# A change to a kernel

A Trainium2 kernel in Tile. Each change is traced through the code before it is run; then its result is given, and at the end why.

## The inputs

From the reference program:

~~~python
D_MODEL = 1024
BATCH = 1
SEQ = 1024
DEPTH = 2
CHUNK = 64
LEFT_CHUNKS = 8
BAND_CHUNKS = LEFT_CHUNKS + 1
BAND = BAND_CHUNKS * CHUNK
HEAD_DIM = 64
MIX_WIDTH = D_MODEL
RWKV_WIDTH = MIX_WIDTH // 2
ATT_WIDTH = MIX_WIDTH - RWKV_WIDTH
RWKV_HEADS = RWKV_WIDTH // HEAD_DIM
ATT_HEADS = ATT_WIDTH // HEAD_DIM
DECAY_LORA = 64
AAA_LORA = 64
GATE_LORA = 128
RWKV_COLS = 3 * RWKV_WIDTH + DECAY_LORA + AAA_LORA + GATE_LORA
IN_COLS = RWKV_COLS + 3 * ATT_WIDTH
MAX_REL = 2 * CHUNK
CONV_WIDTH = 31
D_FF = 4 * D_MODEL
NORM_EPS = 1e-6
LN_EPS = 1e-5
GN_EPS = 64e-5
kernel_name = "rwkv7_chunkattn_conformer_hybrid"
_drawn_inputs = setup_inputs
def setup_inputs(seed: int = 0) -> dict:
    key = jax.random.key(seed)
    ks = jax.random.split(key, 40)
    nrm = lambda i, shape, scale: jax.random.normal(ks[i], shape, jnp.float32) * scale
    gain = lambda i, n: 1.0 + 0.05 * jax.random.normal(ks[i], (n,), jnp.float32)
    return {
        "x": nrm(0, (BATCH, SEQ, D_MODEL), 1.0),
        "l0_norm_mix": gain(1, D_MODEL),
        "l0_w_in": nrm(2, (D_MODEL, IN_COLS), D_MODEL ** -0.5),
        "l0_shift_mu": jax.random.uniform(ks[3], (RWKV_COLS,), jnp.float32),
        "l0_w0": jax.random.uniform(ks[4], (RWKV_WIDTH,), jnp.float32, -6.0, 1.0),
        "l0_w2": nrm(5, (DECAY_LORA, RWKV_WIDTH), DECAY_LORA ** -0.5),
        "l0_a0": nrm(6, (RWKV_WIDTH,), 0.1),
        "l0_a2": nrm(7, (AAA_LORA, RWKV_WIDTH), AAA_LORA ** -0.5),
        "l0_g2": nrm(8, (GATE_LORA, RWKV_WIDTH), GATE_LORA ** -0.5),
        "l0_k_k": 0.85 + nrm(9, (RWKV_WIDTH,), 0.05),
        "l0_k_a": 1.0 + nrm(10, (RWKV_WIDTH,), 0.05),
        "l0_r_k": nrm(11, (RWKV_WIDTH,), 0.1),
        "l0_lnx_w": gain(12, RWKV_WIDTH),
        "l0_lnx_b": nrm(13, (RWKV_WIDTH,), 0.02),
        "l0_rel_bias": nrm(14, (ATT_HEADS, 2 * MAX_REL + 1), 0.5),
        "l0_w_out": nrm(15, (MIX_WIDTH, D_MODEL), MIX_WIDTH ** -0.5),
        "l0_norm_ffn": gain(16, D_MODEL),
        "l0_ffn_up": nrm(17, (D_MODEL, D_FF), D_MODEL ** -0.5),
        "l0_ffn_down": nrm(18, (D_FF, D_MODEL), D_FF ** -0.5),
        "l1_norm_mix": gain(19, D_MODEL),
        "l1_pw1": nrm(20, (D_MODEL, 2 * D_MODEL), D_MODEL ** -0.5),
        "l1_pw1_b": nrm(21, (2 * D_MODEL,), 0.02),
        "l1_dw": nrm(22, (CONV_WIDTH, D_MODEL), CONV_WIDTH ** -0.5),
        "l1_dw_b": nrm(23, (D_MODEL,), 0.02),
        "l1_ln_w": gain(24, D_MODEL),
        "l1_ln_b": nrm(25, (D_MODEL,), 0.02),
        "l1_pw2": nrm(26, (D_MODEL, D_MODEL), D_MODEL ** -0.5),
        "l1_pw2_b": nrm(27, (D_MODEL,), 0.02),
        "l1_norm_ffn": gain(28, D_MODEL),
        "l1_ffn_up": nrm(29, (D_MODEL, D_FF), D_MODEL ** -0.5),
        "l1_ffn_down": nrm(30, (D_FF, D_MODEL), D_FF ** -0.5),
        "final_norm": gain(31, D_MODEL),
    }
def setup_inputs(seed=0):
    import zlib
    import numpy as np
    out = dict(_drawn_inputs(seed))
    spreads = {}
    factors = {'l0_a0': 3.435,
     'l0_k_k': 2.949,
     'l0_lnx_w': 2.683,
     'l0_lnx_b': 6.647,
     'l1_norm_mix': 8.028,
     'l1_pw1_b': 18.493,
     'l1_dw_b': 15.161,
     'l1_ln_b': 7.519,
     'l1_pw2_b': 5.18,
     'l1_ln_w': 3.009}
    for name, (base, spread) in spreads.items():
        noise = np.random.default_rng([zlib.crc32(name.encode()), seed]).standard_normal(out[name].shape)
        drawn = base * np.exp(spread * noise) if base else spread * noise
        out[name] = __import__('jax').numpy.asarray(drawn.astype(out[name].dtype))
    for name, factor in factors.items():
        out[name] = (out[name] * factor).astype(out[name].dtype)
    return out
~~~

## The kernel

This version passes the check below. Parts that the changes do not touch are left out, as marked.

~~~python
import math
from contextlib import ExitStack, contextmanager, nullcontext
import concourse.bass as bass
import concourse.tile as tile
from concourse import mybir
from concourse._compat import with_exitstack
F32 = mybir.dt.float32
F32R = mybir.dt.float32r
AF = mybir.ActivationFunctionType
ALU = mybir.AluOpType
AX = mybir.AxisListType
P = 128
D = 1024
SEQ = 1024
T = 512
KT = 8
KH = 4
C = 64
RT = 256
NCH = RT // C
RW = 512
DFF = 4096
TAPS = 31
EXTW = 767
KEYS = 640
RING = 768
RWKV_TILES = 14
Q0, K0, V0 = 14, 18, 22
VECS = [
# ... lines 30 to 33 left out
VOFF = {}
# ... lines 35 to 38 left out
NVEC = _o
CONSTS = [("ident", 128), ("bones", 128), ("mask", 128), ("xinit", 128), ("scan1", NCH * (C + 1))]
COFF = {}
# ... lines 42 to 45 left out
NCONST = _o
LINE = 32
RUN = 6, 12, 6
def whole(n):
    return -(-n // LINE) * LINE
@with_exitstack
def encoder_trunk(ctx: ExitStack, tc: tile.TileContext, x, vecs, consts, ext, w2a2, g2, w_in, w_out,
                  up0, dn0, pw1, pw2, up1, dn1, out):
    nc = tc.nc
    PS = bass.MemoryType.PSUM
    cpool = ctx.enter_context(tc.tile_pool(name="cpool", bufs=1))
    xpool = ctx.enter_context(tc.tile_pool(name="xpool", bufs=8))
    spool = ctx.enter_context(tc.tile_pool(name="spool", bufs=8))
    wpool = ctx.enter_context(tc.tile_pool(name="wpool", bufs=2))
    dpool = ctx.enter_context(tc.tile_pool(name="dpool", bufs=2))
    tiny = ctx.enter_context(tc.tile_pool(name="tiny", bufs=1))
    dram = ctx.enter_context(tc.tile_pool(name="dram", bufs=1, space=bass.MemoryType.DRAM))
# ... lines 63 to 67 left out
    def psum(tag):
        return ps[tag].tile([P, T], F32, tag=tag, name=tag)
    @contextmanager
    def banks(**counts):
        with ExitStack() as st:
            for tag, n in counts.items():
                ps[tag] = st.enter_context(tc.tile_pool(name="ps_" + tag, bufs=n, space=PS, reuse_waits="tile"))
            yield
    cst = cpool.tile([P, whole(NCONST)], F32, tag="cst", name="cst")
    nc.scalar.dma_start(cst[:, 0:P], consts[:, 0:P])
    nc.scalar.dma_start(cst[:, P:NCONST], consts[:, P:])
    vec = cpool.tile([P, whole(VOFF["dw"])], F32, tag="vec", name="vec")
    nc.scalar.dma_start(vec[:, 0 : VOFF["dw"]], vecs[:, 0 : VOFF["dw"]])
    def con(name, lo=0, n=None):
        n = dict(CONSTS)[name] if n is None else n
        return cst[:, COFF[name] + lo : COFF[name] + lo + n]
    def v(name, j):
        return vec[:, VOFF[name] + j : VOFF[name] + j + 1]
    ident, bones = con("ident"), con("bones")
    ones = cpool.tile([P, P], F32, tag="ones", name="ones")
    nc.gpsimd.memset(ones[:], 1.0)
    small = cpool.tile([P, LINE], F32, tag="small", name="small")
# ... lines 90 to 96 left out
    OMM = VOFF["dw"]
# ... lines 98 to 102 left out
    offd = cpool.tile([P, 4, 16], F32, tag="offd", name="offd")
# ... lines 104 to 107 left out
    cent = cpool.tile([P, C], F32, tag="cent", name="cent")
    nc.vector.tensor_tensor(out=cent[:], in0=ident[:, 0:C], in1=ident[:, C:P], op=ALU.add)
    nc.vector.tensor_scalar(cent[:], cent[:], -1.0 / C, None, op0=ALU.add)
    sfin = cpool.tile([P, 4, C], F32, tag="sfin", name="sfin")
    nc.gpsimd.memset(sfin[:], 0.0)
    pd = [dram.tile([P, SEQ], F32, tag=f"pd{i}", name=f"pd{i}") for i in range(Q0)]
    vd = dram.tile([SEQ, RW], F32, tag="vd", name="vd")
    ph = {i: dram.tile([P, SEQ], F32, tag=f"ph{i}", name=f"ph{i}") for i in range(Q0, V0)}
    pl = {i: dram.tile([P, SEQ], F32, tag=f"pl{i}", name=f"pl{i}") for i in range(Q0, V0)}
    yd = [dram.tile([P, SEQ], F32, tag=f"yd{i}", name=f"yd{i}") for i in range(KT)]
    xd = [[dram.tile([P, T], F32, tag=f"xd{h}_{i}", name=f"xd{h}_{i}") for i in range(KT)] for h in range(2)]
    level = {"run": 10, "support": 1_000_000, "mixer": 2_000_000, "attn": 3_000_000, "dense": 4_000_000}
    class At:
        def __init__(self, name):
            self.name = name
        def __enter__(self):
            self.save = tc.cur_priority
            tc.cur_priority = level[self.name]
        def __exit__(self, *a):
            level[self.name] = tc.cur_priority
            tc.cur_priority = self.save
    runs = {"n": 0, "size": 1, "head": None}
    def dense(*a, **k):
        lead = runs["n"] % runs["size"] == 0
        with At("dense" if lead else "run"):
            ins = nc.tensor.matmul(*a, **k)
        if lead:
            runs["head"] = ins
        else:
            tc.add_manual_dep(ins.ins, runs["head"].ins.name,
                              mybir.DependencyInfo(mybir.DependencyClass.NoSync, mybir.DependencyReason.DATA),
                              reason="dense steps in runs")
        runs["n"] += 1
    class Visit:
        def __init__(self, ready=None):
            self.last, self.ready = None, ready
        def __call__(self, issue, *a, **k):
            with At("run") if self.last is not None else nullcontext():
                ins = issue(*a, **k)
            if self.last is None and self.ready is not None:
                tc.add_manual_dep(ins.ins, self.ready.ins.name,
                                  mybir.DependencyInfo(mybir.DependencyClass.Sync, mybir.DependencyReason.DATA),
                                  reason="a visit begins when its last bank is free")
            if self.last is not None:
                tc.add_manual_dep(ins.ins, self.last.ins.name,
                                  mybir.DependencyInfo(mybir.DependencyClass.NoSync, mybir.DependencyReason.DATA),
                                  reason="one visit to an array shape")
            self.last = ins
    def run_of(n):
        runs.update(n=0, size=n)
    def boost():
        return At("support")
    def tmp(tag="t1"):
        return dpool.tile([P, T], F32, tag=tag, name=tag)
    def split(src, k, scale=None):
        pool = extra[0] if extra[0] is not None and k < 2 else spool
        hi = pool.tile([P, T], F32R, tag="xh", name="xh")
        lo = pool.tile([P, T], F32R, tag="xl", name="xl")
        if scale is None:
            nc.scalar.copy(hi[:], src)
            nc.vector.tensor_tensor(out=lo[:], in0=src, in1=hi[:].bitcast(F32), op=ALU.subtract)
        else:
            nc.scalar.activation(hi[:], src, AF.Copy, scale=scale)
            nc.vector.scalar_tensor_tensor(out=lo[:], in0=src, scalar=scale, in1=hi[:].bitcast(F32),
                                           op0=ALU.mult, op1=ALU.subtract)
        return hi, lo
    ALL = slice(0, T)
    class Stat:
        def __init__(self, pool=None, pre="", ps=None):
            self.acc, self.pool, self.pre, self.ps, self.r = None, pool or dpool, pre, ps or "d", None
        def add(self, src, cols=ALL):
            if self.acc is None:
                self.acc = self.pool.tile([P, T], F32, tag=self.pre + "acc", name="acc", bufs=1)
                nc.scalar.activation(self.acc[:], src, AF.Square)
            else:
                sq = self.pool.tile([P, T], F32, tag=self.pre + "t2", name="t2")
                nc.scalar.activation(sq[:, cols], src[:, cols], AF.Square)
                nc.vector.tensor_tensor(out=self.acc[:, cols], in0=self.acc[:, cols], in1=sq[:, cols], op=ALU.add)
        def sums(self, eps_col=0):
            q = psum("o" if wide[0] and self.ps == "d" else self.ps)
            with At("dense") if wide[0] else nullcontext():
                for j in range(4):
                    nc.tensor.matmul(q[:, j : j + 1], self.acc[:, j * P : (j + 1) * P], ones[:, 0:1], start=True, stop=True)
            c = tiny.tile([P, 4], F32, tag="rc", name="rc", bufs=4)
            nc.vector.tensor_scalar(c[:], q[:, 0:4], 1.0 / D, kc[:, eps_col : eps_col + 1], op0=ALU.mult, op1=ALU.add)
            nc.vector.reciprocal(out=c[:], in_=c[:])
            nc.scalar.activation(c[:], c[:], AF.Sqrt)
            self.part = q, c
        def spread(self):
            q, c = self.part
            with At("dense") if wide[0] else nullcontext():
                for j in range(4):
                    nc.tensor.transpose(q[:, j * P : (j + 1) * P], c[:, j : j + 1].to_broadcast([P, P]), ident)
            self.r = self.pool.tile([P, T], F32, tag=self.pre + "rstd", name="rstd", bufs=1)
            nc.scalar.copy(self.r[:], q[:])
        def rstd(self, eps_col=0):
            if self.r is None:
                self.sums(eps_col)
                self.spread()
            return self.r
    def weight_part(src, n):
        raw = wpool.tile([P, KH, P], F32, tag="wr", name="wr", bufs=4)
        nc.sync.dma_start(raw[:].rearrange("p a b -> p (a b)").rearrange("p (k n) -> p k n", n=n),
                          src.rearrange("(k p) n -> p k n", p=P))
        hi = wb[0].tile([P, KH, P], F32R, tag="wh", name="wh")
        lo = wb[0].tile([P, KH, P], F32R, tag="wl", name="wl")
        nc.scalar.copy(hi[:], raw[:])
        nc.vector.tensor_tensor(out=lo[:], in0=raw[:], in1=hi[:].bitcast(F32), op=ALU.subtract)
        return hi, lo
    def weights(w, row0, m):
        return [weight_part(w[row0 + k0 * P : row0 + (k0 + KH) * P, P * m : P * m + P], P) for k0 in range(0, KT, KH)]
    SPARE = ["d", "d", "a", "a"]
    def gemm(w, row0, mts, rhs, evac, st=None, first=(), taper=False, after=None, halves=False):
        mts = list(mts)
        step = 2 if wide[0] else 1
# ... lines 223 to 226 left out
        if taper:
            cuts = (slice(0, T // 2), slice(T // 2, T)) if halves else (ALL,)
            units[-1:] = [([m], c) for c in cuts for m in units[-1][0]]
        held, late_m, loaded = [], [], {}
        def tail():
            with boost():
                for m, c in late_m:
                    after(m, c)
            late_m.clear()
        def flush():
            with boost():
                for m, c, q in held:
                    evac(m, q, c)
            held.clear()
        def get(m):
            if m not in loaded:
                loaded[m] = weights(w, row0, m)
            return loaded[m]
        for i, (grp, cols) in enumerate(units):
            with boost():
                ws = [first[i]] if i < len(first) else [get(m) for m in grp]
            qs = [psum(SPARE[i] if first and i < len(SPARE) else "d") for _ in grp]
            for k in range(KT):
                if i == 1 and k == 6 and late is not None:
# ... lines 251 to 274 left out
    IN_ORDER = [12, 13] + [t for j in range(4) for t in (j, 4 + j, 8 + j)] + list(range(14, 22))
    def load_x(h, xrp, out=None):
        raws = [xrp.tile([P, KT * P], F32, tag="xr", name="xr", bufs=4) for _ in range(4)]
        def fetch(lo, hi):
            for t in range(4):
                nc.sync.dma_start(raws[t][:, lo:hi], x[h * T + t * P : h * T + (t + 1) * P, lo:hi])
# ... lines 281 to 291 left out
        for k in range(KT):
            q = psum("w" if k % 2 else "a") if h == 0 else psum("w")
            for t in range(4):
                nc.tensor.transpose(q[:, t * P : (t + 1) * P], raws[t][:, k * P : (k + 1) * P], ident)
            if h == 0:
                rhs.append(split(q[:], k, v("g0", k)))
                xt = xpool.tile([P, T], F32, tag="x", name="x")
                if k % 2:
                    nc.vector.tensor_copy(xt[:], q[:])
                else:
                    nc.scalar.copy(xt[:], q[:])
                xs.append(xt)
            else:
                xt = xrp.tile([P, T], F32, tag="xo", name="xo", bufs=2)
                nc.scalar.copy(xt[:], q[:])
                nc.sync.dma_start(xd[1][k][:], xt[:])
                st.add(xt[:])
# ... lines 309 to 311 left out
    def reload_x(h, lp):
        rhs = []
        with boost():
            for k in range(KT):
                xt = lp.tile([P, T], F32, tag="xo", name="xo", bufs=4)
                nc.sync.dma_start(xt[:], xd[h][k][:])
                rhs.append(split(xt[:], k, v("g0", k)))
        return rhs
    def w_in_gemm(h, rhs, st, first=()):
        def evac(m, q, cols):
# ... lines 322 to 326 left out
            else:
                nc.vector.tensor_tensor(out=s[:], in0=q[:], in1=rstd[:], op=ALU.mult)
            ts = slice(h * T, (h + 1) * T)
            if Q0 <= m < V0:
                hi = tmp("t2")
                nc.scalar.copy(hi[:].bitcast(F32R), s[:])
                nc.vector.tensor_tensor(out=s[:].bitcast(F32R), in0=s[:], in1=hi[:], op=ALU.subtract)
                nc.gpsimd.dma_start(ph[m][:, ts], hi[:])
# ... lines 335 to 339 left out
        run_of(RUN[2])
        qs = [psum(tag) for tag in SPARE]
        for k in range(KT):
            with boost():
# ... lines 344 to 346 left out
            for t, q in enumerate(qs):
                ts = slice(t * P, (t + 1) * P)
                dense(q[:], xh[:, ts], hi, start=(k == 0), stop=False)
                dense(q[:], xl[:, ts], hi, start=False, stop=False)
# ... lines 351 to 356 left out
    def rwkv(h, rp, nbuf):
        keep = {}
        for n, w in (("xdt", C), ("wx", C + 1)):
            t = rp.tile([P, whole(NCH * w)], F32, tag=n, name=n)
            t = keep[n] = t[:, 0 : NCH * w].rearrange("p (c t) -> p c t", t=w)
            nc.gpsimd.memset(t, 0.0)
        for i in range(2):
            t = keep["xt", i] = rp.tile([P, NCH, 2, C], F32, tag=f"xt{i}", name=f"xt{i}")
# ... lines 365 to 383 left out
    def rwkv_block(tb, rp, nbuf, keep):
        t0 = tb * RT
        lora_in = {}
        def e(tag="e", bufs=6):
            return rp.tile([P, RT], F32, tag=tag, name=tag, bufs=bufs)
        def load_p(ct):
            t = rp.tile([P, whole(RT + 1)], F32, tag="pt", name="pt", bufs=2)
            if tb == 0:
                nc.gpsimd.memset(t[:, 0:1], 0.0)
                nc.sync.dma_start(t[:, 1 : RT + 1], pd[ct][:, 0:RT])
            else:
                nc.sync.dma_start(t[:, 0 : RT + 1], pd[ct][:, t0 - 1 : t0 + RT])
            return t
        def mix(ct, dst):
            t = load_p(ct)
            d = e()
            nc.scalar.activation(d[:], t[:, 1 : RT + 1], AF.Copy, scale=vec[:, OMM + ct : OMM + ct + 1])
            nc.vector.scalar_tensor_tensor(out=dst, in0=t[:, 0:RT], scalar=v("mu", ct), in1=d[:],
                                           op0=ALU.mult, op1=ALU.add)
        def bank():
            return psum("w")
        def rbank():
            return bank()[:, 0:RT]
        def vbank():
            return psum("v")[:, 0:RT]
        def cbank():
            return psum("c")
        def head_sums(q, src):
            for b in range(RT // P):
                nc.tensor.matmul(q[:, 2 * b : 2 * b + 2], src[:, b * P : (b + 1) * P], bones[:, 0 : C + 1 : C],
                                 start=True, stop=True)
            return tiny.tile([P, 4], F32, tag="hs", name="hs", bufs=3)
        def head_spread(q, r, wide):
            nc.scalar.copy(wide[:].rearrange("p (h c) -> p h c", c=C), r[:].unsqueeze(2).to_broadcast([P, 4, C]))
            for b in range(RT // P):
                nc.tensor.transpose(q[:, b * P : (b + 1) * P], wide[:, b * P : (b + 1) * P], ident)
        def shared():
# ... lines 421 to 423 left out
            sg = rp.tile([P, RT], F32, tag="sg", name="sg", bufs=2)
# ... lines 425 to 428 left out
            for i, s in enumerate((slice(0, C), slice(C, P))):
                o = slice(C - C * i, P - C * i)
                st = lora_in[i] = rp.tile([P, RT], F32R, tag=f"xl{i}", name=f"xl{i}", bufs=1)
                nc.scalar.copy(st[s, :], xwa[s, :])
                nc.vector.tensor_tensor(out=st[o, :], in0=xwa[s, :], in1=st[s, :].bitcast(F32), op=ALU.subtract)
        def prep(hp, u):
            if not lora_in:
                shared()
                yield
            wx = keep["wx"]
            cs = slice(P * hp, P * hp + P)
            r, k = e(), e()
            mix(hp, r[:])
            mix(4 + hp, k[:])
            vp = rp.tile([P, RT], F32, tag="vp", name="vp", bufs=nbuf - 1)
            mix(8 + hp, vp[:])
            yield
            wps = rbank()
            aps = rbank()
            for i, q in enumerate((wps, aps)):
                nc.tensor.matmul(q, lora[i][:, cs], lora_in[i][:], start=True, stop=False)
                nc.tensor.matmul(q, lora[2 + i][:, cs], lora_in[i][:], start=False, stop=True)
            d3 = lambda a: a.rearrange("p (c t) -> p c t", t=C)
            tw = e()
# ... lines 453 to 456 left out
            dx = rp.tile([P, whole(NCH * (C + 1))], F32, tag="dx", name="dx", bufs=1)
            dx = dx[:, 0 : NCH * (C + 1)].rearrange("p (c t) -> p c t", t=C + 1)
            nc.vector.tensor_tensor_scan(dx.rearrange("p c t -> p (c t)"), wx.rearrange("p c t -> p (c t)"),
                                         con("scan1"), 0.0, ALU.mult, ALU.add)
            dinv = e()
            nc.vector.reciprocal(out=d3(dinv[:]), in_=dx[:, :, 1 : C + 1])
            dc = tiny.tile([P, NCH], F32, tag="dc", name="dc", bufs=3)
            nc.gpsimd.tensor_copy(dc[:], dx[:, :, C])
            yield
            ksq = e()
            nc.scalar.activation(ksq[:], k[:], AF.Square, scale=v("k_k", hp))
            sps = rbank()
            inv = head_sums(sps, ksq)
            nc.scalar.activation(inv[:], sps[:, 0:4], AF.Sqrt)
            nc.vector.tensor_scalar(inv[:], inv[:], 1e-12, None, op0=ALU.max)
            nc.vector.reciprocal(out=inv[:], in_=inv[:])
            yield
            head_spread(sps, inv, e())
            yield
            kkn = e()
            nc.vector.scalar_tensor_tensor(out=kkn[:], in0=k[:], scalar=v("k_k", hp), in1=sps,
                                           op0=ALU.mult, op1=ALU.mult)
            ar = rp.tile([P, NCH, 2 * C], F32, tag="ar", name="ar", bufs=nbuf)
# ... lines 480 to 484 left out
            bk = rp.tile([P, NCH, 2 * C], F32, tag="bk", name="bk", bufs=nbuf - 1)
            for lo, off in ((0, 0), (64, C)):
                s = slice(lo, lo + 64)
                nc.vector.scalar_tensor_tensor(out=bk[s, :, off : off + C], in0=d3(aa[s, :]), scalar=0.5,
                                               in1=d3(kkn[s, :]), op0=ALU.mult, op1=ALU.mult)
            nc.scalar.activation(ta[:], ta[:], AF.Identity, bias=half[:, 12 + hp : 13 + hp],
# ... lines 491 to 493 left out
            for lo, off in ((0, C), (64, 0)):
                s = slice(lo, lo + 64)
                nc.vector.tensor_tensor(out=bk[s, :, off : off + C], in0=d3(kp[s, :]), in1=d3(dinv[s, :]), op=ALU.mult)
            yield
            bon = e()
            nc.vector.scalar_tensor_tensor(out=bon[:], in0=r[:], scalar=v("r_k", hp), in1=kp[:],
                                           op0=ALU.mult, op1=ALU.mult)
            bps = rbank()
            nc.tensor.matmul(bps, bones, bon[:], start=True, stop=True)
            bv = rp.tile([P, RT], F32, tag="bv", name="bv", bufs=nbuf)
            freed = nc.vector.tensor_tensor(out=bv[:], in0=bps, in1=vp[:], op=ALU.mult)
            yield
            g = rp.tile([P, NCH, 2, 2, C], F32, tag="g", name="g", bufs=nbuf)
            mask = con("mask").rearrange("p (k t) -> p k t", k=2).unsqueeze(1).to_broadcast([P, 4, 2, C])
            for q4 in range(NCH // 4):
                mb = [bank(), bank()]
                visit = Visit(freed)
                for j in range(4):
                    c = 4 * q4 + j
                    for hd in range(2):
                        s = slice(64 * hd, 64 * hd + 64)
                        visit(nc.tensor.matmul, mb[hd][:, j * P : (j + 1) * P], bk[s, c, :], ar[s, c, :],
                              start=True, stop=True)
                for hd in range(2):
                    nc.vector.tensor_tensor(out=g[:, 4 * q4 : 4 * q4 + 4, :, hd, :],
                                            in0=mb[hd][:].rearrange("p (j k t) -> p j k t", k=2, t=C),
                                            in1=mask, op=ALU.mult)
            msc = dram.tile([2, 16, 16, 16], F32, tag=f"msc{tb}{hp}", name="msc")
# ... lines 522 to 526 left out
            nb = rp.tile([P, 16 * 16], F32, tag="nb", name="nb", bufs=nbuf - 1)
            m0 = msc[:]
            for hd in range(2):
                nc.sync.dma_start(nb[C * hd : C * hd + C, :],
                                  bass.AP(tensor=m0.tensor, offset=m0.offset + 4096 * hd,
                                          ap=[[0, 4], [256, 16], [1, 256]]))
            u.update(hp=hp, g=g, ar=ar, bk=bk, vp=vp, dc=dc, bv=bv, nb=nb)
        def invert(u):
            hp, g, nb = u["hp"], u["g"], u["nb"]
            xi = rp.tile([P, 4, 16], F32, tag="xi", name="xi", bufs=1)
            x0 = con("xinit").rearrange("p (a b) -> p a b", b=32)
            nc.vector.tensor_tensor(out=xi[:], in0=x0[:, :, 0:16], in1=x0[:, :, 16:32], op=ALU.add)
            pairs = nb[:].rearrange("p (s r two) -> p r two s", two=2, r=8)
            fold = rp.tile([P, 8, 16], F32, tag="pr", name="fold", bufs=1)
            nc.vector.tensor_tensor(out=fold[:], in0=pairs[:, :, 0, :],
                                    in1=nb[:, 1 : 1 + 34 * 7 + 1 : 34].unsqueeze(2).to_broadcast([P, 8, 16]),
                                    op=ALU.mult)
            nc.vector.tensor_tensor(out=pairs[:, :, 1, :], in0=pairs[:, :, 1, :], in1=fold[:], op=ALU.add)
            nc.vector.memset(nb[:, 0 : 16 * 16 : 17], 1.0)
            for r in range(8):
                n = 2 * r + 2
                pr = rp.tile([P, 2, 4, 16], F32, tag="pr", name="pr", bufs=1)
                nc.vector.tensor_tensor(out=pr[:, :, :, 0:n],
                                        in0=pairs[:, r, :, 0:n].unsqueeze(2).to_broadcast([P, 2, 4, n]),
                                        in1=xi[:, :, 0:n].unsqueeze(1).to_broadcast([P, 2, 4, n]), op=ALU.mult)
                nc.vector.tensor_reduce(out=xi[:, :, n - 2 : n].rearrange("p j r -> p r j"), in_=pr[:, :, :, 0:n],
                                        op=ALU.add, axis=AX.X)
                if r == 4:
                    yield
            xsc = dram.tile([2, 16, 16, 16], F32, tag=f"xsc{tb}{hp}", name="xsc")
            x0 = xsc[:]
            for hd in range(2):
                nc.sync.dma_start(bass.AP(tensor=x0.tensor, offset=x0.offset + 4096 * hd,
                                          ap=[[64, 4], [256, 16], [1, 64]]),
                                  xi[C * hd : C * hd + C, :, :].rearrange("p a b -> p (a b)"))
            xd16 = keep["xdt"]
            for hd in range(2):
                for b in range(4):
                    p0 = 64 * hd + 16 * b
                    nc.sync.dma_start(xd16[p0 : p0 + 16, :, 16 * b : 16 * b + 16],
                                      xsc[hd, 4 * b : 4 * b + 4, :, :].rearrange("i j r -> j i r"))
            xn = e("e2", 2)
            nc.vector.transpose(out=xn[:], in_=xd16.rearrange("p c t -> p (c t)"))
            blk = lambda a: a.rearrange("p (c t) -> p c t", t=C)
            hs = [slice(0, C), slice(C, P)]
            tq = vbank()
            for c in range(NCH):
                for hd, s in enumerate(hs):
                    nc.tensor.matmul(tq[s, c * C : c * C + C], g[s, c, 0, hd, :], xn[s, c * C : c * C + C],
                                     start=True, stop=True)
            yield
            at = rp.tile([P, RT], F32, tag="at", name="at", bufs=1)
            nc.vector.tensor_tensor(out=blk(at[:]), in0=blk(tq),
                                    in1=offd[:].rearrange("p a b -> p (a b)").unsqueeze(1).to_broadcast([P, NCH, C]),
                                    op=ALU.mult)
            rhs = xd16
            for i in range(3):
                uq = vbank()
                for c in range(NCH):
                    for s in hs:
                        nc.tensor.matmul(uq[s, c * C : c * C + C], at[s, c * C : c * C + C], rhs[s, c, :],
                                         start=True, stop=True)
                yield
                if i < 2:
                    rhs = blk(e("e2", 2)[:])
                    nc.vector.tensor_tensor(out=rhs, in0=blk(uq), in1=xd16, op=ALU.add)
            xt = u["xt"] = keep["xt", hp % 2]
            for hd, s in enumerate(hs):
                nc.vector.tensor_tensor(out=xt[s, :, hd, :], in0=blk(uq)[s, :, :], in1=xd16[s, :, :], op=ALU.add)
        def stacks(u):
            bk, vp = u["bk"], u["vp"]
            bkt = rp.tile([P, NCH, 2, C], F32, tag="bkt", name="bkt", bufs=nbuf - 1)
            vs = rp.tile([P, 2, 2, NCH, C], F32, tag="vs", name="vs", bufs=nbuf - 1)
            u.update(bkt=bkt, vs=vs)
            tp = psum("v")
            for c in range(NCH):
                nc.tensor.transpose(tp[:, c * P : (c + 1) * P], bk[:, c, :], ident)
            nc.scalar.copy(bkt[:].rearrange("p c h t -> p (c h t)"), tp[:])
            yield
            tp = vbank()
            halves = ((0, slice(0, C), slice(C, P)), (1, slice(C, P), slice(0, C)))
            for c in range(NCH):
                for hd, s, o in halves:
                    nc.tensor.matmul(tp[o, c * C : c * C + C], vp[s, c * C : c * C + C], cent[s, :], start=True, stop=True)
            for hd, s, o in halves:
                nc.scalar.copy(vs[o, :, hd, :, :].rearrange("p k c t -> p k (c t)"),
                               tp[o, :].unsqueeze(1).to_broadcast([C, 2, RT]))
            yield
        def late(u):
            g, ar, hp = u["g"], u["ar"], u["hp"]
            for hd in range(2):
                s = slice(64 * hd, 64 * hd + 64)
                nc.scalar.copy(g[s, :, 0, hd, :], ar[s, :, 0:C])
        def chain(u):
            hp, g, ar, dc, bkt, vs, xt = (u[n] for n in ("hp", "g", "ar", "dc", "bkt", "vs", "xt"))
            uv, sv = vs[:, 0, :, :, :], vs[:, 1, :, :, :]
            hs = [slice(0, 64), slice(64, 128)]
            for hd in range(2):
                nc.vector.tensor_copy(sv[hs[hd], hd, 0, :], sfin[hs[hd], hp, :])
            cb = cbank()
            zp, up, sp = cb[:, 0:P], cb[:, 0:C], cb[:, P : 2 * P]
            own = [slice(0, C), slice(C, P)]
            for c in range(NCH):
                nc.tensor.matmul(zp, g[:, c, 0, :, :].rearrange("p h t -> p (h t)"), sv[:, :, c, :], start=True, stop=True)
                zs = rp.tile([P, C], F32, tag="zs", name="zs", bufs=2)
                nc.vector.tensor_copy(zs[hs[0], :], zp[hs[0], own[0]])
                nc.scalar.copy(zs[hs[1], :], zp[hs[1], own[1]])
                nc.tensor.matmul(up, xt[:, c, :, :].rearrange("p h t -> p (h t)"), zs[:], start=True, stop=True)
                nc.vector.tensor_copy(uv[hs[0], 0, c, :], up[hs[0], :])
                nc.scalar.copy(uv[hs[1], 1, c, :], up[hs[1], :])
                sd = rp.tile([P, C], F32, tag="sd", name="sd", bufs=1)
                for hd in range(2):
                    nc.scalar.activation(sd[hs[hd], :], sv[hs[hd], hd, c, :], AF.Copy, scale=dc[hs[hd], c : c + 1])
                nc.tensor.matmul(sp, bkt[:, c, :, :].rearrange("p h t -> p (h t)"), uv[:, :, c, :], start=True, stop=True)
                for hd in range(2):
                    dst = sv[hs[hd], hd, c + 1, :] if c + 1 < NCH else sfin[hs[hd], hp, :]
                    nc.vector.scalar_tensor_tensor(out=dst, in0=sp[hs[hd], own[hd]], scalar=dc[hs[hd], c : c + 1],
                                                   in1=sd[hs[hd], :], op0=ALU.mult, op1=ALU.add)
                yield
            yp = cb[:, RT : 2 * RT]
            chunks = [(c, slice(c * C, c * C + C)) for c in range(NCH)]
            for c, cc in chunks:
                for hd in range(2):
                    nc.tensor.matmul(yp[hs[hd], cc], sv[hs[hd], hd, c, :], ar[hs[hd], c, C : 2 * C],
                                     start=(c == 0), stop=False)
            for c, cc in chunks:
                for hd in range(2):
                    nc.tensor.matmul(yp[hs[hd], cc], uv[:, hd, c, :], g[:, c, 1, hd, :],
                                     start=False, stop=(c == NCH - 1))
            y = e("e3", 2)
            nc.scalar.copy(y[:], yp)
            yield
            u["y"] = y
        def finish(u):
            hp, yc, bv = u["hp"], u["y"], u["bv"]
            sq = e("e3", 2)
            nc.scalar.activation(sq[:], yc[:], AF.Square)
            vq = vbank()
            rs = head_sums(vq, sq)
            nc.scalar.activation(rs[:], vq[:, 0:4], AF.Sqrt, bias=kc[:, 2:3], scale=1.0 / C)
            nc.vector.reciprocal(out=rs[:], in_=rs[:])
            yield
            head_spread(vq, rs, e("e3", 2))
            nc.vector.scalar_tensor_tensor(out=yc[:], in0=yc[:], scalar=v("lnx_w", hp), in1=vq,
                                           op0=ALU.mult, op1=ALU.mult)
            nc.vector.scalar_tensor_tensor(out=yc[:], in0=yc[:], scalar=v("lnx_b", hp), in1=bv[:],
                                           op0=ALU.add, op1=ALU.add)
            gp = vbank()
            nc.tensor.matmul(gp, g2s[:, P * hp : P * hp + P], lora_in["sg"][:], start=True, stop=True)
            nc.vector.tensor_tensor(out=yc[:], in0=yc[:], in1=gp, op=ALU.mult)
            nc.gpsimd.dma_start(yd[hp][:, t0 : t0 + RT], yc[:])
        def stage2(u):
            yield from stacks(u)
            yield from invert(u)
            late(u)
        def stage3(u):
            yield from chain(u)
            yield from finish(u)
        out = []
        for hp in range(4):
# ... lines 687 to 689 left out
    def attention(h, ap):
        ql = ap.tile([P, 2, P], F32, tag="ql", name="ql")
        nc.gpsimd.memset(ql[C:P, 0, :], 0.0)
        nc.gpsimd.memset(ql[0:C, 1, :], 0.0)
        for hp in range(4):
            kk = ap.tile([P, 2, RING], F32, tag="kk", name="kk", bufs=1)
            heads = lambda a: a.rearrange("(hd p) t -> p hd t", p=C)
            def load_keys(j, n):
                at = slice(j * P % RING, j * P % RING + n * P)
                src = slice(j * P, (j + n) * P)
                for hd, s in enumerate((slice(0, C), slice(C, P))):
                    o = slice(C - C * hd, P - C * hd)
                    nc.sync.dma_start(kk[s, hd, at], ph[K0 + hp][s, src])
                    nc.sync.dma_start(kk[o, hd, at], pl[K0 + hp][s, src])
            vts = {}
            def keys(j):
                vt = ap.tile([P, P], F32, tag="vt", name="vt", bufs=6)
                nc.sync.dma_start(vt[:], vd[j * P : (j + 1) * P, hp * P : (hp + 1) * P])
                vts[j] = vt
            bias = []
            for hd in range(2):
                b = ap.tile([P, KEYS], F32, tag=f"bias{hd}", name=f"bias{hd}")
# ... lines 712 to 717 left out
            for qi in range(4):
                p = 4 * h + qi
                k0 = max(0, p - 4)
                qq = ap.tile([P, 2, P], F32, tag="qq", name="qq", bufs=2)
                for half_ in (slice(0, C), slice(C, P)):
                    nc.sync.dma_start(qq[half_, :, :], heads(ph[Q0 + hp][:, p * P : (p + 1) * P]))
                for hd, s in enumerate((slice(0, C), slice(C, P))):
                    nc.sync.dma_start(ql[s, hd, :], pl[Q0 + hp][s, p * P : (p + 1) * P])
                new = [j for j in range(k0, p + 1) if j not in vts]
# ... lines 727 to 736 left out
                for hd in range(2):
                    pt = ap.tile([P, KEYS], F32, tag="pt", name="pt", bufs=3)
                    st = tiny.tile([P, 8], F32, tag="st", name="st", bufs=4)
                    for i, (lo, hi) in enumerate(cuts):
                        sb = psum("a")
                        at = (k0 * P + lo) % RING
                        ks = slice(at, at + hi - lo)
                        nc.tensor.matmul(sb[:, 0 : hi - lo], qq[:, hd, :].bitcast(F32R), kk[:, hd, ks].bitcast(F32R),
                                         start=True, stop=False)
                        nc.tensor.matmul(sb[:, 0 : hi - lo], ql[:, hd, :].bitcast(F32R), kk[:, hd, ks].bitcast(F32R),
                                         start=False, stop=True)
                        nc.vector.tensor_tensor_reduce(out=pt[:, lo:hi], in0=sb[:, 0 : hi - lo],
                                                       in1=bias[hd][:, b0 + lo : b0 + hi],
# ... lines 750 to 759 left out
                for hd in range(2):
                    pT = ap.tile([P, KEYS], F32, tag="pt", name="pT", bufs=3)
                    for j0 in range(0, nkt, 4):
                        q = psum("a")
                        n = min(4, nkt - j0)
                        for j in range(n):
                            nc.tensor.transpose(q[:, j * P : (j + 1) * P], pr[hd][:, (j0 + j) * P : (j0 + j + 1) * P], ident)
                        nc.scalar.copy(pT[:, j0 * P : (j0 + n) * P], q[:, 0 : n * P])
                    pts.append(pT)
                ob = psum("a")
                visit = Visit()
                for j in reversed(range(nkt)):
                    for hd in (1, 0):
                        cs = slice(hd * C, hd * C + C)
                        visit(nc.tensor.matmul, ob[cs, 0:P], vts[k0 + j][:, cs], pts[hd][:, j * P : (j + 1) * P],
                              start=(j == nkt - 1), stop=(j == 0))
                yo = ap.tile([P, P], F32, tag="yo", name="yo", bufs=1)
                nc.vector.tensor_copy(yo[:], ob[:, 0:P])
                nc.gpsimd.dma_start(yd[4 + hp][:, p * P : (p + 1) * P], yo[:])
    def fetch_x(h):
        xs = []
        for k in range(KT):
            t = xpool.tile([P, T], F32, tag="x", name="x")
            nc.sync.dma_start(t[:], xd[h][k][:])
            xs.append(t)
        return xs
    def stash_x(h, xs):
        for k in range(KT):
            nc.gpsimd.dma_start(xd[h][k][:], xs[k][:])
    def residual_gemm(w, row0, rhs, xs, bias=None, last=None, taper=False, after=None, halves=False):
        def evac(m, q, cols):
            if bias is None:
                nc.vector.tensor_tensor(out=xs[m][:, cols], in0=q[:, cols], in1=xs[m][:, cols], op=ALU.add)
            else:
                nc.vector.scalar_tensor_tensor(out=xs[m][:], in0=q[:], scalar=v(bias, m), in1=xs[m][:],
                                               op0=ALU.add, op1=ALU.add)
            if last is not None:
                last(m, cols)
        gemm(w, row0, range(KT), rhs, evac, taper=taper, after=after, halves=halves)
    def norm_collect(xs, gname):
        st = Stat()
        rhs = [None] * KT
        def last(m, cols):
            if gname is not None:
                rhs[m] = split(xs[m][:], m, v(gname, m))
            st.add(xs[m][:], cols)
        return st, rhs, last
    def mixer_out(h, xs, mp):
        with boost():
            rhs = []
            for k in range(KT):
                t = mp.tile([P, T], F32, tag="mh", name="mh")
                nc.sync.dma_start(t[:], yd[k][:, h * T : (h + 1) * T])
                rhs.append(split(t[:], k))
        st, nrhs, last = norm_collect(xs, "g1")
        residual_gemm(w_out, 0, rhs, xs, last=last)
        return nrhs, st
    def ffn(xs, rhs, rst, up, dn, mp, nxt, out_to=None, late=None):
# ... lines 818 to 823 left out
        def evac(m, q, cols):
            rstd = rst.rstd()
            t = tmp("t1")
            nc.vector.scalar_tensor_tensor(out=t[:], in0=q[:], scalar=0.0, in1=rstd[:], op0=ALU.max, op1=ALU.mult)
            sq = tmp("t2")
            nc.scalar.activation(sq[:], t[:], AF.Square)
            hi = mp.tile([P, T], F32R, tag="mh", name="mh")
            nc.scalar.activation(hi[:], t[:], AF.Square)
            lo = mp.tile([P, T], F32R, tag="ml", name="ml")
            nc.vector.tensor_tensor(out=lo[:], in0=sq[:], in1=hi[:].bitcast(F32), op=ALU.subtract)
            mids[m // KT][m % KT] = (hi, lo)
        done = 0
        for grp in range(groups):
# ... lines 837 to 843 left out
            residual_gemm(dn, grp * D, mids[grp], xs, last=last if end else None, taper=end and nxt is None,
                          after=out_to.add if end and out_to is not None else None,
                          halves=out_to is not None and out_to.final)
        return nrhs, st
    def glu(h, rhs, st, up):
        us = [None] * KT
        hold = {}
        def evac(m, q, cols):
# ... lines 852 to 856 left out
            else:
# ... lines 858 to 861 left out
                u = up.tile([P, T + TAPS - 1], F32, tag="u", name="u", bufs=8)
# ... lines 863 to 870 left out
    def conv(us, up):
        cs = []
        acc = up.tile([P, T], F32, tag="cmean", name="cmean", bufs=1)
        for j in range(KT):
            c = up.tile([P, T], F32, tag="cv", name="cv", bufs=8)
# ... lines 876 to 881 left out
            if j == 0:
                nc.scalar.copy(acc[:], c[:])
            else:
                nc.vector.tensor_tensor(out=acc[:], in0=acc[:], in1=c[:], op=ALU.add)
            cs.append(c)
        return cs, acc
    def conv_norm(cs, acc, up):
        mp = psum("w")
        with At("dense"):
            nc.tensor.matmul(mp[:], ones[:], acc[:], start=True, stop=True)
        st = Stat(up, "c", "w")
        for j in range(KT):
# ... lines 894 to 901 left out
    def pw2_block(cs, xs):
        with boost():
            rhs = [split(cs[k][:], k) for k in range(KT)]
        st, nrhs, last = norm_collect(xs, "g3")
        residual_gemm(pw2, 0, rhs, xs, bias="pw2_b", last=last)
        return nrhs, st
    class Out:
        def __init__(self, h, xs, op, final):
            self.h, self.xs, self.op, self.final, self.st = h, xs, op, final, None
            self.o = [None] * 8
            self.r = tiny.tile([P, 4], F32, tag="orst", name="orst", bufs=2)
        def add(self, m, cols):
            n = tmp("t1")
            nc.scalar.activation(n[:, cols], self.xs[m][:, cols], AF.Copy, scale=v("gf", m))
            q = psum("o")
            c2, j = divmod(m, 4)
            ts = range(cols.start // P, cols.stop // P)
# ... lines 919 to 921 left out
            for t in ts:
                if self.o[4 * c2 + t] is None:
                    self.o[4 * c2 + t] = self.op.tile([P, T + TAPS - 1], F32, tag="u", name="u", bufs=8)
# ... lines 925 to 927 left out
                else:
                    nc.scalar.copy(dst, src)
            if self.final and m == KT - 1:
                self.write(ts)
        def finish(self):
            with boost():
                self.write(range(4))
        def write(self, ts):
            q = psum("o")
            for t in ts:
                with At("dense"):
                    nc.tensor.matmul(q[:, t : t + 1], self.st.acc[:, t * P : (t + 1) * P], ones[:, 0:1], start=True, stop=True)
            w = slice(ts[0], ts[-1] + 1)
            r = self.r
            nc.scalar.activation(r[:, w], q[:, w], AF.Sqrt, bias=kc[:, 0:1], scale=1.0 / D)
            nc.vector.reciprocal(out=r[:, w], in_=r[:, w])
            for c2 in range(2):
                for t in ts:
                    rows = slice(self.h * T + t * P, self.h * T + (t + 1) * P)
                    o = self.o[4 * c2 + t][:, 0:T]
                    if t % 2:
# ... lines 949 to 952 left out
    with banks(d=2, w=2, v=1, c=1, a=2), tc.tile_pool(name="lop", bufs=1) as lop, tc.tile_pool(name="wp1", bufs=4) as wb[0]:
        lora = [lop.tile([P, RW], F32R, tag=f"lora{i}", name=f"lora{i}") for i in range(4)]
        for i in range(2):
            nc.gpsimd.memset(lora[2 + i][C - C * i : P - C * i, :].bitcast(F32), 0.0)
        g2s = lop.tile([P, RW], F32, tag="g2s", name="g2s")
        nc.scalar.dma_start(g2s[:], g2)
        bs = ExitStack()
        bp = bs.enter_context(tc.tile_pool(name="bp", bufs=1, reuse_waits="tile"))
        with tc.tile_pool(name="xrp", bufs=4, reuse_waits="tile") as xrp:
            with boost():
                xa, ra, sa, first = load_x(0, xrp)
                for i, s in enumerate((slice(0, C), slice(C, P))):
                    raw = xrp.tile([P, RW], F32, tag=f"lr{i}", name="lr", bufs=1)
                    for half_ in (slice(0, C), slice(C, P)):
                        nc.scalar.dma_start(raw[half_, :], w2a2[s, :])
                    nc.scalar.copy(lora[i][:], raw[:])
                    nc.vector.tensor_tensor(out=lora[2 + i][s, :], in0=raw[s, :], in1=lora[i][s, :].bitcast(F32), op=ALU.subtract)
            w_in_gemm(0, ra, sa, first)
# ... lines 971 to 973 left out
            es = xrp.tile([8, KT * P], F32, tag="xr", name="es", bufs=4)
            nc.sync.dma_start(es[:, 0:EXTW], ext)
            rows = dram.tile([8, EXTW], F32, tag="rows", name="rows")
            nc.sync.dma_start(rows[:], es[:, 0:EXTW])
            extd = []
            for i in range(8):
                t = dram.tile([P, EXTW + 1], F32, tag=f"ext{i}", name=f"ext{i}")
# ... lines 981 to 983 left out
        with ExitStack() as es:
            rp, ap, lp = (es.enter_context(tc.tile_pool(name=n, bufs=1, reuse_waits="tile")) for n in ("rp", "ap", "lp"))
# ... lines 986 to 991 left out
        with tc.tile_pool(name="mp", bufs=8, reuse_waits="tile") as mp, tc.tile_pool(name="rp2", bufs=1, reuse_waits="tile") as rp, tc.tile_pool(name="ap2", bufs=1, reuse_waits="tile") as ap:
# ... lines 993 to 999 left out
            stash_x(0, xa)
    wide[0] = True
    run_of(1)
    with banks(d=5, w=1, o=2), tc.tile_pool(name="wp2", bufs=8, reuse_waits="tile") as wb[0], tc.tile_pool(name="mp2", bufs=10, reuse_waits="tile") as mp, tc.tile_pool(name="sx", bufs=4, reuse_waits="tile") as extra[0], tc.tile_pool(name="up", bufs=1, reuse_waits="tile") as up:
        dwt = up.tile([P, KT * TAPS], F32, tag="dwt", name="dwt")
        nc.scalar.dma_start(dwt[:], vecs[:, VOFF["dw"] : NVEC])
        halo = up.tile([P, KT, TAPS - 1], F32, tag="halo", name="halo")
# ... lines 1007 to 1026 left out
        r, s = pw2_block(cb, xb)
        ffn(xb, r, s, up1, dn1, mp, None, Out(1, xb, up, True))
        deferred.pop()()
_INS = ["x", "vecs", "consts", "ext", "w2a2", "g2", "w_in", "w_out", "up0", "dn0", "pw1", "pw2", "up1", "dn1"]
_OUTS = [((1024, 1024), "float32")]
# ... lines 1032 to 1067 left out
def kernel(**inputs):
# ... lines 1069 to 1076 left out
    for name in _INS:
        a = _np.ascontiguousarray(data[name])
        arrays[f"in_{name}_dram"] = a
        args.append(nc.dram_tensor(f"in_{name}_dram", a.shape, _mybir.dt.from_np(a.dtype), kind="ExternalInput").ap())
    for i, (shape, dtype) in enumerate(_OUTS):
        dt = _mybir.dt.from_np(_np.dtype(dtype))
        args.append(nc.dram_tensor(f"out_{i}_dram", shape, dt, kind="ExternalOutput").ap())
# ... lines 1084 to 1088 left out
~~~

## The check

Each version is built for the chip and then run in the instruction-level simulator with its race detector on. The run must end, and the outputs must be finite and agree with the reference within bounds. A version can fail by a data race, a semaphore race, a deadlock, NaN or inf, wrong values, a read of memory that it has not written, or a refusal by the build. The simulator fills memory that was never written with NaN and refuses most reads of bytes that still belong to an earlier tile. Tile gives a tile its slot at its first write; tiles of one tag take their slots in the order in which the code first writes them, while other ready work may be reordered; a deadlock over slots is found when the kernel is built.

## Change 1, to the kernel above

~~~diff
--- before.py
+++ after.py
@@ -569,16 +569,25 @@
             nc.vector.transpose(out=xn[:], in_=xd16.rearrange("p c t -> p (c t)"))
             blk = lambda a: a.rearrange("p (c t) -> p c t", t=C)
             hs = [slice(0, C), slice(C, P)]
-            tq = vbank()
+            tq, tv = vbank(), rbank()
+            visit = Visit()
             for c in range(NCH):
                 for hd, s in enumerate(hs):
-                    nc.tensor.matmul(tq[s, c * C : c * C + C], g[s, c, 0, hd, :], xn[s, c * C : c * C + C],
-                                     start=True, stop=True)
+                    visit(nc.tensor.matmul, tq[s, c * C : c * C + C], g[s, c, 0, hd, :], xn[s, c * C : c * C + C],
+                          start=True, stop=True)
+            vp, vs = u["vp"], u["vs"]
+            for c in range(NCH):
+                for s, o in (hs, hs[::-1]):
+                    visit(nc.tensor.matmul, tv[o, c * C : c * C + C], vp[s, c * C : c * C + C], cent[s, :],
+                          start=True, stop=True)
             yield
             at = rp.tile([P, RT], F32, tag="at", name="at", bufs=1)
             nc.vector.tensor_tensor(out=blk(at[:]), in0=blk(tq),
                                     in1=offd[:].rearrange("p a b -> p (a b)").unsqueeze(1).to_broadcast([P, NCH, C]),
                                     op=ALU.mult)
+            for hd, o in ((0, hs[1]), (1, hs[0])):
+                nc.scalar.copy(vs[o, :, hd, :, :].rearrange("p k c t -> p k (c t)"),
+                               tv[o, :].unsqueeze(1).to_broadcast([C, 2, RT]))
             rhs = xd16
             for i in range(3):
                 uq = vbank()
@@ -594,7 +603,7 @@
             for hd, s in enumerate(hs):
                 nc.vector.tensor_tensor(out=xt[s, :, hd, :], in0=blk(uq)[s, :, :], in1=xd16[s, :, :], op=ALU.add)
         def stacks(u):
-            bk, vp = u["bk"], u["vp"]
+            bk = u["bk"]
             bkt = rp.tile([P, NCH, 2, C], F32, tag="bkt", name="bkt", bufs=nbuf - 1)
             vs = rp.tile([P, 2, 2, NCH, C], F32, tag="vs", name="vs", bufs=nbuf - 1)
             u.update(bkt=bkt, vs=vs)
@@ -602,15 +611,6 @@
             for c in range(NCH):
                 nc.tensor.transpose(tp[:, c * P : (c + 1) * P], bk[:, c, :], ident)
             nc.scalar.copy(bkt[:].rearrange("p c h t -> p (c h t)"), tp[:])
-            yield
-            tp = vbank()
-            halves = ((0, slice(0, C), slice(C, P)), (1, slice(C, P), slice(0, C)))
-            for c in range(NCH):
-                for hd, s, o in halves:
-                    nc.tensor.matmul(tp[o, c * C : c * C + C], vp[s, c * C : c * C + C], cent[s, :], start=True, stop=True)
-            for hd, s, o in halves:
-                nc.scalar.copy(vs[o, :, hd, :, :].rearrange("p k c t -> p k (c t)"),
-                               tp[o, :].unsqueeze(1).to_broadcast([C, 2, RT]))
             yield
         def late(u):
             g, ar, hp = u["g"], u["ar"], u["hp"]
~~~

### Trace

1. The diff, hunk by hunk.
- Hunk 1, `invert`: adds `tv = rbank()` (PSUM tag "w", `[P, 0:256]` fp32) beside `tq = vbank()` (tag "v"). One `Visit()` chains the 8 `tq` matmuls and 8 moved matmuls that write `tv` from `vp` and `cent`. After the `yield` and the `at` multiply, two scalar copies go from `tv` into `vs`.
- Hunk 2, `stacks`: `vp` is no longer unpacked.
- Hunk 3, `stacks`: the second `vbank()`, its 8 matmuls, two copies and one `yield` are removed.

2. Values. Old: `hd=0, s=0:64, o=64:128`, and `hd=1` the reverse. New: `(hs, hs[::-1])` gives `s=0:64, o=64:128`, then the reverse. The copies use `(0, hs[1]), (1, hs[0])`, the same pairing. Columns run 0:64 for c=0, 128:192 for c=2, 192:256 for c=3, all inside 256. `tv` is fully written before the copies read it, and the arithmetic is unchanged.

3. First write of `vs`. `stage2` runs `stacks`, which does `u.update(bkt=bkt, vs=vs)`, before `invert`, so `u["vs"]` exists. The moved copies are still the first write, and `chain` reads `vs` in stage 3, after `invert`. The halves `vs[s, :, hd]` are filled by `chain` as before. No read comes ahead of its write.

4. Operands. `vp[s, 64 columns]` and `cent[s, :]` are fp32 SBUF with the same start partition. The output is PSUM at partition 0 or 64, 64 columns. ScalarE reads PSUM and writes SBUF, which is legal. Every matmul has `start=True, stop=True`; later `first_mm` clears touch bits, not data, and nothing accumulates in `tv`.

5. Row tiles in one bank. The Trainium skill, "PSUM — Partial Sum Buffer", states that two TensorE writes from different row tiles of one tiling mode into one bank × quadrant collide, and that different quadrants of one bank are independent. In `tv`, row tile 0:64 writes partitions 64:128 (quadrants 2, 3) and row tile 64:128 writes 0:64 (quadrants 0, 1). In `tq` each row tile writes its own half. Within either tile the two row tiles never share a quadrant. `tq` and `tv` come from separate pools and so separate banks.

6. Row tiles across successive occupants of a "w" bank. `mb[hd]` is written on all 128 partitions from row tile `hd`, and `tv` may take that bank next. A slot is released only after all accessors finish, including the vector read `in0=mb[hd][:]`, which waits on the matmuls. The same holds for the tile after `tv`, which waits on the two copies. That orders the reuse.

7. Slots of tag "w": `banks(d=2, w=2, ...)` gives two. Users in `prep`, by segment: `wps` and `aps` together; `sps`, held from `head_sums` across two `yield`s to `kkn`; `bps`; `mb = [bank(), bank()]` together. `tv` is now held from its matmuls across one `yield` to its copies. The driver that interleaves `prep`, `stage2` and `stage3` (lines 365 to 383, 687 to 689) is left out, so which `prep` segment falls inside that `yield` is not printed.

8. Does program order give a cycle? A segment traced between the `tv` matmuls and the copies may ask for both slots (`wps`/`aps` or `mb`) while `tv` holds one. For `mb`, that segment's second tile waits for `tv` to be released, which needs the copies; `aps` can also take the slot of `wps`. The copies depend on the `tv` matmuls and on a slot for `vs`, not on data from that segment. Ready work may be reordered, so the copies can go ahead. For `mb`, both tiles are needed at once: the chain is `mb[0]` j=0, `mb[1]` j=0, and so on. If `mb[0]` takes one slot and `tv`, first written earlier in tag order, holds the other, `mb[1]` waits only for the copies.

9. The `vs` slot. `vs` has `bufs=nbuf - 1`, and `nbuf` is set in lines left out. With unit u in stage 2 and u-1 in stage 3, the copies for u need either a second slot or the release of u-1's `vs`, which follows the `yp` matmuls of `chain(u-1)`. `chain` uses bank "c", `zs`, `sd`, `sfin` and `e3`, and takes no "w" or "v" slot. Its inputs come from `prep` and stage 2 of u-1, traced earlier. So the release of `vs(u-1)` does not wait on "w", and this path ends without a cycle.

10. The chain through `Visit`. The first `tv` matmul has a NoSync edge to the last `tq` matmul, so `tv` is written only once `tq` holds the single "v" slot. Can `tq` wait on something that needs "w" behind `tv`? Earlier "v" holders are `tp`, `uq`, `vq` and `gp`. `vq` is held across one `yield` in `finish(u-1)`: if the `tq` segment is traced inside that gap, `tq` waits for `head_spread(vq, ...)` and the `lnx_w` multiply. Those need `e3` and `yc`, not "w". `gp` follows `tq` in tag order and waits on the `at` multiply, which reads `tq` only and does not need `tv`. A `prep` tile ordered after `tv` waits, but `finish(u-1)` reads `bv(u-1)`, made long before. No printed edge returns from later "w" tiles to `tq`.

11. `sps` held while `tv` and another tile want "w". `sps` plus `tv` fill both slots; `sps` releases through work needing only `e` and `hs` tiles, `tv` through the copies into `vs` (step 9). Tag `e` (6 slots) is used by `prep` alone among these stages, `invert` using `e2`. `load_x(1)` and its `psum("w")` users sit in partly omitted code; their readers as printed need `xo`, `acc` and "t2" tiles only.

12. Longer life of `vp` (`bufs=nbuf - 1`). The last read moves behind `tq`, which depends on `g(u)`, `xn` and `xd16`. `mix(8 + hp, vp[:])` of a later unit waits for that release while holding `r` and `k` in `e`. `invert(u)` needs nothing from that later `prep`. One remaining path is tag order: if the later unit's `wps` is traced before `tv(u)`, then `tv` follows `wps`, which needs `lora_in` and not `vp`. If `bps` precedes `tv(u)`, its release needs `vp(u+1)`; with one `vp` slot that would wait on `tv(u)`, yet `tv` could still take the second slot unless `mb(u+1)` also precedes it. `bk` shares `nbuf - 1` and is released early in `stacks`, so a single slot is not excluded by the printed lines.

13. Removed waits and shifted interleave. The "v" pool loses one occupant, which only drops waits. `stage2` has one `yield` fewer, so its segments pair one step earlier with `prep` and `finish`. `xd16` and `xt` are shared tiles used within `invert` in trace order; `xt` alternates on `hp % 2` and is written earlier by one step relative to `chain(u-1)`, which reads the other one.

14. Weighing. Values, operand legality and bank use hold. The open risk is a slot deadlock at build: `tv` adds a claimant to the two "w" slots and delays the release of `vp`. Counting yields, `tq` falls at step 3 of `stage2`, while `mb` comes at step 7 or later of `prep`, so under an even interleave `tv(u)` precedes `bps` and `mb` of the next unit and the cycle of step 12 does not form. The riskiest new access is the write of `tv` into a reused "w" bank, closed by the slot release of step 6. The forecast is a pass, with deadlock the next most likely outcome.

Verdict before the run: it passes the check (chance of passing: 70 in 100).

### Result

The version passed the check.

## Why change 1 passed

A near version failed with a data race:

~~~text
PsumBankConflict: PSUM bank conflict (core 0): PE WRITE(v_1771) and the earlier PE WRITE(v_1771) both use PSUM bank 4, partitions 64-95, and nothing orders them: the earlier instruction is PE instruction #554 and engine PE is only synchronized with PE instructions through #532. PSUM collision: two Tensor Engine matmuls from different row tiles (stationary operands at SBUF partitions 64 and 0, tiling mode 64x64) write the same PSUM bank quadrant (partitions 64-127 and 64-127) without ordering. The PE array runs different row tiles of one tiling mode concurrently; on trn2 this is NRT error 1004 (PSUM_COLLISION) at 4 or more fp32 columns per matmul and silently wrong sums at 1-2 columns.
[cut]
~~~

From that version to this one:

~~~diff
--- before.py
+++ after.py
@@ -570,6 +570,5 @@
             blk = lambda a: a.rearrange("p (c t) -> p c t", t=C)
             hs = [slice(0, C), slice(C, P)]
-            pair = psum("v")
-            tq, tv = pair[:, 0:RT], pair[:, RT : 2 * RT]
+            tq, tv = vbank(), rbank()
             visit = Visit()
             for c in range(NCH):
~~~

The weak place is the join inside the new `visit` chain, where the last `tq` matmuls are followed by the first `tv` matmuls. For `tq` the row tile at partition 64 writes partitions 64:128 (`tq[s, ...]`). For `tv` the halves cross (`tv[o, ...]` from `vp[s, ...]`), so the row tile at partition 0 writes partitions 64:128. The rule is in the Trainium skill, "PSUM — Partial Sum Buffer": two TensorE writes from different row tiles of one tiling mode into one bank and quadrant collide, at disjoint columns as well for engine pairs, while other banks or quadrants are safe.

The near version cut both from `pair = psum("v")`. Its message names one tile twice, `v_1771` in bank 4, stationary operands at partitions 64 and 0, both writing partitions 64-127: likely the last `tq` matmul with `hd=1` and the first `tv` matmul. `visit` adds only NoSync edges, which fix queue order and did not count as synchronization.

`tq, tv = vbank(), rbank()` takes the two tiles from pools "v" and "w", so they lie in different banks. The original kernel kept these matmuls in separate `vbank()` tiles, with slot reuse waiting on the readers. No slot deadlock was found at build; the chip is not run.

The trace in hindsight. The forecast was right. Step 5 decided it: "`tq` and `tv` come from separate pools and so separate banks", though step 14 ranked bank reuse and deadlock above it.

Step 13 is too broad in "its segments pair one step earlier": only the segments of `invert` move, while the first segment of `stacks` stays where it was. In step 14, "`tq` falls at step 3 of `stage2`" holds, recounted: one `yield` in `stacks`, one at `r == 4`, then `tq`.

Steps 7 to 12 and the interleave argument of step 14 rested on the left-out driver and on `nbuf`. The clean build settles the slot doubts over "w", `vs` and `vp`.

To carry over. When matmuls with 64-partition operands are moved next to each other on TensorE, list for each the start partition of its stationary operand and the bank and quadrants it writes. Two row tiles of one tiling mode that write the same quadrants of one bank must be kept apart, for instance by separate PSUM tiles, or a wait or an explicit drain between them; different columns of that bank and a NoSync ordering edge do not separate them.
